# A change to a kernel

A Trainium2 kernel in raw Bass. Each change is traced through the code before it is run; then its result is given, and at the end why.

## The inputs

From the reference program:

~~~python
D_MODEL = 1024
BATCH = 1
SEQ = 256
DEPTH = 2
DEC_BATCH = 8
DEC_SEQ = 8
PAST_LEN = 2048
PAGE_SIZE = 128
N_META = 16
MIX_WIDTH = D_MODEL
POOL_WIDTH = MIX_WIDTH // 2
CONV_WIDTH = MIX_WIDTH - POOL_WIDTH
POOL_WINDOWS = (2, 4, 8, 16)
N_POOL_GROUPS = len(POOL_WINDOWS)
POOL_GROUP = POOL_WIDTH // N_POOL_GROUPS
POOL_BUF = max(POOL_WINDOWS) - 1
CONV_KERNEL = 31
CONV_BUF = CONV_KERNEL - 1
IN_COLS = POOL_WIDTH + 2 * CONV_WIDTH
D_FF = ((8 * D_MODEL // 3 + 255) // 256) * 256
N_EXPERTS = 8
TOP_K = 2
EXPERT_FF = 7 * D_MODEL // 2
N_DENSE = (DEPTH + 1) // 2
N_MOE = DEPTH // 2
RMS_EPS = 1e-6
LN_EPS = 1e-5
kernel_name = 'hybrid_pool_conformer_conv_decoder_step'
_drawn_inputs = setup_inputs
def setup_inputs(seed: int = 0) -> dict:
    key = jax.random.key(seed)
    ks = jax.random.split(key, 24)
    f32 = jnp.float32
    def nrm(k, shape, scale):
        return jax.random.normal(k, shape, f32) * scale
    return {
        'x_prompt': nrm(ks[0], (BATCH, SEQ, D_MODEL), 1.0),
        'x_sample': nrm(ks[1], (DEC_BATCH, DEC_SEQ, D_MODEL), 1.0),
        'state_pool': nrm(ks[2], (DEPTH, DEC_BATCH, POOL_BUF, POOL_WIDTH), 1.0),
        'state_conv': nrm(ks[3], (DEPTH, DEC_BATCH, CONV_BUF, CONV_WIDTH), 0.5),
        'meta_tokens': nrm(ks[4], (N_META, D_MODEL), 1.0),
        'norm1_g': 1.0 + nrm(ks[5], (DEPTH, D_MODEL), 0.02),
        'w_in': nrm(ks[6], (DEPTH, D_MODEL, IN_COLS), D_MODEL ** -0.5),
        'pool_w': nrm(ks[7], (DEPTH, N_POOL_GROUPS, POOL_GROUP, POOL_GROUP), POOL_GROUP ** -0.5),
        'pool_scale': 1.0 + nrm(ks[8], (DEPTH, POOL_WIDTH), 0.02),
        'conv_dw_w': nrm(ks[9], (DEPTH, CONV_KERNEL, CONV_WIDTH), CONV_KERNEL ** -0.5),
        'conv_dw_b': nrm(ks[10], (DEPTH, CONV_WIDTH), 0.02),
        'conv_ln_g': 1.0 + nrm(ks[11], (DEPTH, CONV_WIDTH), 0.02),
        'conv_ln_b': nrm(ks[12], (DEPTH, CONV_WIDTH), 0.02),
        'conv_pw_w': nrm(ks[13], (DEPTH, CONV_WIDTH, CONV_WIDTH), CONV_WIDTH ** -0.5),
        'w_out': nrm(ks[14], (DEPTH, MIX_WIDTH, D_MODEL), MIX_WIDTH ** -0.5),
        'norm2_g': 1.0 + nrm(ks[15], (DEPTH, D_MODEL), 0.02),
        'ffn_w_gate': nrm(ks[16], (N_DENSE, D_MODEL, D_FF), D_MODEL ** -0.5),
        'ffn_w_up': nrm(ks[17], (N_DENSE, D_MODEL, D_FF), D_MODEL ** -0.5),
        'ffn_w_down': nrm(ks[18], (N_DENSE, D_FF, D_MODEL), D_FF ** -0.5),
        'router_w': nrm(ks[19], (N_MOE, D_MODEL, N_EXPERTS), D_MODEL ** -0.5),
        'moe_w_gate': nrm(ks[20], (N_MOE, N_EXPERTS, D_MODEL, EXPERT_FF), D_MODEL ** -0.5),
        'moe_w_up': nrm(ks[21], (N_MOE, N_EXPERTS, D_MODEL, EXPERT_FF), D_MODEL ** -0.5),
        'moe_w_down': nrm(ks[22], (N_MOE, N_EXPERTS, EXPERT_FF, D_MODEL), EXPERT_FF ** -0.5),
        'final_norm_g': 1.0 + nrm(ks[23], (D_MODEL,), 0.02),
    }
def setup_inputs(seed=0):
    import zlib
    import numpy as np
    out = dict(_drawn_inputs(seed))
    spreads = {}
    factors = {}
    for name, (base, spread) in spreads.items():
        noise = np.random.default_rng([zlib.crc32(name.encode()), seed]).standard_normal(out[name].shape)
        drawn = base * np.exp(spread * noise) if base else spread * noise
        out[name] = jnp.asarray(drawn.astype(out[name].dtype))
    for name, factor in factors.items():
        out[name] = (out[name] * factor).astype(out[name].dtype)
    return out
~~~

## The kernel

This version passes the check below. Parts that the changes do not touch are left out, as marked.

~~~python
from contextlib import ExitStack
import concourse.bass as bass
from concourse import mybir
F32 = mybir.dt.float32
F32R = mybir.dt.float32r
I32 = mybir.dt.int32
U32 = mybir.dt.uint32
ALU = mybir.AluOpType
ACT = mybir.ActivationFunctionType
AX = mybir.AxisListType
ds = bass.ds
P = 128
MM_BANKS = 6
# ... lines 14 to 17 left out
def hybrid_trunk(nc, x_prompt, x_sample, state_pool, state_conv, meta_tokens, norm1_g, w_in, pool_w,
# ... lines 19 to 21 left out
    D = x_prompt.shape[2]
# ... lines 23 to 30 left out
    NE = router_w.shape[2]
    EF = moe_w_gate.shape[3]
    KD = D // P
    TP = META + SEQ
    T = TP + DB * DS
    TT = T // 3
    KC = CW // P
    NG = PW // P
# ... lines 39 to 47 left out
    PE_TILES, DVE_TILE = (0, 2, 3), 1
    Y_ORDER = (1, 0, 2, 3)
# ... lines 50 to 56 stand in the diff
    W_AT, D_AT = (0, 1, 2, 5, 6, 11), (3, 4, 7, 8, 9, 10)
    S_POOL_W, S_PW, S_OUT = 12, 13, 14
# ... lines 59 to 80 left out
    GROUP = {}
    def plan(*names):
        for name in names:
            GROUP[name] = len(GROUP)
    plan(*[("x", k) for k in range(KD // 2)], ("params",), *[("x", k) for k in range(KD // 2, KD)])
    for l in range(L):
# ... lines 87 to 91 left out
        plan(*[("win", l, g) for g in POOL_ORDER[2:]], *[("pool", l, g) for g in POOL_ORDER[:2]])
        plan(*[("pw", l, m) for m in range(KC)], *[("pool", l, g) for g in POOL_ORDER[2:]])
        for m in range(KD):
            plan(("wout", l, m))
# ... lines 96 to 101 stand in the diff
            plan(*[("gu", u, i) for u in range(FF // 256) for i in range(4)])
            plan(*[("down", m) for m in range(KD)])
    N_GROUPS = len(GROUP)
    xg = nc.dram_tensor("xg", (CHUNKS * P, D), F32, kind="Internal").ap()
# ... lines 106 to 109 left out
    with ExitStack() as ctx:
        def sem(name):
            return ctx.enter_context(nc.semaphore(name))
        def sb(name, shape, dt=F32, at=ctx):
            return at.enter_context(nc.sbuf_tensor(name, shape, dt))
# ... lines 115 to 118 left out
        ident = sb("ident", [P, P])
        ones = sb("ones", [P, P])
        before = sb("before", [P, P])
# ... lines 122 to 127 left out
        rwg = sb("rwg", [P, KD, NE])
        nt = sb("nt", [P, 3, 4])
        NG1, NG2, PSC, DWB, LNG, LNB = (0, KD), (16, KD), (32, NG), (40, KC), (48, KC), (56, KC)
        def col(l, which, k):
            c = which[0] + l * which[1] + k
            return params[:, c:c + 1]
# ... lines 134 to 169 left out
        moe = ctx
        gb = sb("gb", [TT, 2, D], F32, moe)
        yt = sb("yt", [TT, 3, D], F32, moe)
        hn = sb("hn", [TT, 3, D], F32, moe)
        og = sb("og", [TT, 2, 3, D], F32, moe)
        hs = og[:, 1]
        xg_hi = sb("xg_hi", [P, KD, P], F32R, moe)
        xg_lo = sb("xg_lo", [P, KD, P], F32R, moe)
        act_s = sb("act_s", [P, 512], F32, moe)
# ... lines 179 to 183 left out
        earlier_e = sb("earlier_e", [P, NE, NE], F32, moe)
        extra_base = sb("extra_base", [P, NE], F32, moe)
# ... lines 186 to 188 left out
        top_i = sb("top_i", [TT, 3, 8], U32, moe)
        top_f = sb("top_f", [TT, 3, 2], F32, moe)
# ... lines 191 to 197 stand in the diff
        row_i = sb("row_i", [TT, 3, 2], I32, moe)
        lower = sb("lower", [TT, 2, 3], F32, moe)
        part_gate = sb("part_gate", [TT, 2, 3], F32, moe)
        out_row = sb("out_row", [TT, 2, 3], F32, moe)
        out_row_i = sb("out_row_i", [TT, 2, 3], I32, moe)
        out_gate = sb("out_gate", [TT, 2, 3], F32, moe)
        last_base = sb("last_base", [TT, 1], F32, moe)
        last_pos = sb("last_pos", [TT, 3], F32, moe)
        early_gate = sb("early_gate", [TT, 3], F32, moe)
# ... lines 207 to 210 left out
        cnt = sb("cnt", [P, NE], F32, moe)
        extra = sb("extra", [P, NE], F32, moe)
        before_e = sb("before_e", [P, NE, NE], F32, moe)
        key_e = sb("key_e", [P, NE], F32, moe)
# ... lines 215 to 218 left out
        pick_e = h[:].rearrange("p k t -> p (k t)")[:, 2 * D:2 * D + 12 * NE].rearrange("p (i e) -> p i e", i=6)
        key_sum = sb("key_sum", [P, 1], F32, moe)
        eids_f = sb("eids_f", [P, 8], F32, moe)
        table_load = sb("table_load", [1, 2], F32, moe)
# ... lines 223 to 230 stand in the diff
        LAST_BANKS = [ps[:, i, :] for i in (0, 1, 2, 5, 6, 7)]
        landed = [sem(f"landed{i}") for i in range(RAW)]
        hi_done, lo_done, w_used = sem("hi_done"), sem("lo_done"), sem("w_used")
        mm_done, evac = sem("mm_done"), sem("evac")
        consts = sem("consts")
# ... lines 236 to 253 left out
        packed = sem("packed")
        rw_landed = sem("rw_landed")
# ... lines 256 to 262 stand in the diff
        routed, extra_done = sem("routed"), sem("extra_done")
        top_done, route_step = sem("top_done"), sem("route_step")
        filled, rows_done, x_sent, x_rows, x_in = (
            sem(n) for n in ("filled", "rows_done", "x_sent", "x_rows", "x_in"))
        gather_done, xg_hi_done, xg_lo_done = (sem(n) for n in ("gather_done", "xg_hi_done", "xg_lo_done"))
        g_done, u_done, e_silu, e_f, t_done, ft_hi_done, ft_lo_done, d_done = (
# ... lines 269 to 273 left out
        out_rows_done, y_added = sem("out_rows_done"), sem("y_added")
# ... lines 275 to 332 left out
        def squared(k):
            return scratch[:, k, :] if k < 4 else y_pool[:, k - 4, :]
# ... lines 335 to 387 left out
        def split_hi_dense(act, n):
            r, hi, lo = parts(n, slot_size(n))
            if is_diag(n):
# ... lines 391 to 398 left out
                for j in range(taps):
                    at = (l * KC + c) * TAPS + a + j
                    if k in ACT_DIAG:
                        nc.scalar.activation(hi[:, j * P:(j + 1) * P], ident[:], ACT.Copy,
                                             scale=tap_hi[:, at:at + 1].bitcast(F32)).then_inc(diag_hi_act, 1)
# ... lines 404 to 513 left out
        def _(pool):
            step = [0]
            def link(ins):
                step[0] += 1
                ins.then_inc(pool_step, 1)
                pool.wait_ge(pool_step, step[0])
# ... lines 520 to 544 left out
            def mixer_layer(l):
# ... lines 546 to 560 left out
                pool.sem_inc(ext_zero, 1)
                for g in POOL_ORDER:
# ... lines 563 to 580 left out
                    pool.sem_inc(pooled, 1)
# ... lines 582 to 587 left out
                pool.sem_inc(packed, 1)
                if l == 0:
                    squares(1)
                else:
                    pool.wait_ge(mm_done, GROUP[("pool", 1, POOL_ORDER[-1])] + 1)
                    for i, g in enumerate((norm2_g[1:2, :], final_norm_g.rearrange("(a d) -> a d", a=1))):
                        pool.dma_start(gb[:, i, :], g.broadcast_to([TT, D])
                                       ).then_inc(gb_landed, 16)
# ... lines 596 to 606 left out
            pool.sem_inc(consts, 1)
            def fold(x, out):
                n = 2 * NE
                while n > 2:
# ... lines 611 to 625 stand in the diff
            for t in range(3):
                for k in (0, 1):
                    nc.gpsimd.indirect_dma_start(
                        out=xg, out_offset=bass.IndirectOffsetOnAxis(ap=row_i[:, t, k:k + 1], axis=0),
# ... lines 630 to 636 stand in the diff
            link(nc.gpsimd.memset(key[:, 0, 0:1], 0.0))
            for e in range(1, NE):
# ... lines 639 to 643 left out
            flat = key[:].rearrange("p c e -> p (c e)")
# ... lines 645 to 653 left out
            pool.sem_inc(extra_done, 1)
            def gather_outputs(i, t, done):
# ... lines 656 to 662 stand in the diff
            link(nc.gpsimd.tensor_scalar(early_gate[:], last_pos[:], 0.0, None, ALU.is_lt))
            link(nc.gpsimd.tensor_tensor(early_gate[:], early_gate[:], out_gate[:, 1, :], ALU.mult))
# ... lines 665 to 667 left out
            pool.dma_start(last_bc, last_row.rearrange("(a t) -> a t", a=1).broadcast_to([P, T])).then_inc(last_landed, 16)
# ... lines 669 to 686 left out
        def split_hi_gu(act, i, s):
            r, hi, _ = parts(FFN_BASE + s)
            act.wait_ge(landed[(FFN_BASE + s) % RAW], i * 16 + loads(FFN_BASE + s))
            act.wait_ge(mm_done, i * 12 + (GU0 + 2 * (s - SPLIT + 1)))
            nc.scalar.activation(hi, r, ACT.Copy).then_inc(hi_done, 1)
        def split_lo_gu(dve, i, s):
            r, hi, lo = parts(FFN_BASE + s)
            dve.wait_ge(hi_done, i * 6 + (FFN_BASE + s + 1))
            nc.vector.tensor_tensor(lo, r, hi.bitcast(F32), ALU.subtract).then_inc(lo_done, 1)
        @block.scalar
        def _(act):
# ... lines 698 to 711 left out
            def mixer_layer(l):
                b = MIX_BASE[l]
                if l == 0:
                    split_to(b + W_AT[1])
                    for t, dump in enumerate((y, z, scratch)):
                        flat = dump[0:TT].rearrange("p k t -> p (k t)")[:, 0:D]
# ... lines 718 to 721 left out
                    nc.scalar.activation(tap_hi[:], params[:, 64:], ACT.Copy).then_inc(tap_hi_done, 1)
                split_to(b + W_AT[2])
                split_to(b + D_AT[0])
                def past_rows():
# ... lines 726 to 731 left out
                    for i in (0, 1):
                        act.wait_ge(mm_done, GROUP[("past_conv", l, i)] + 1)
                        nc.scalar.activation(
                            conv_ext[:, 2 * i:2 * i + 2, CSEG:CEXT].rearrange("p g (b t) -> p g b t", b=DB)[:, :, :, 0:CB],
                            ps[:, GROUP[("past_conv", l, i)] % MM_BANKS, 0:2 * DB * CB].rearrange(
                                "p (g b t) -> p g b t", g=2, b=DB), ACT.Copy).then_inc(evac, 1)
                def conv_with_bias(c):
                    act.wait_ge(evac, GROUP[("conv", l, c)])
                    act.wait_ge(mm_done, GROUP[("conv", l, c)] + 1)
                    nc.scalar.activation(y[:, c, 0:TP], ps[:, GROUP[("conv", l, c)] % MM_BANKS, 0:TP], ACT.Identity,
                                         bias=col(l, DWB, c)).then_inc(y_prompt_ready, 1)
                    act.wait_ge(y_prompt_ready, 2 * l + PE_TILES.index(c) + 1)
                    act.sem_inc(evac, 1)
# ... lines 745 to 762 left out
                def pooled_high(g):
                    q = POOL_ORDER.index(g)
                    act.wait_ge(pooled, NG * l + q + 1)
                    nc.scalar.activation(pooled_at(g)[0], y_pool[:, g, :], ACT.Copy).then_inc(pooled_hi, 1)
                def m_high(name, k, scale):
                    act.wait_ge(mm_done, GROUP[name] + 1)
# ... lines 769 to 775 left out
                for c in range(KC):
                    act.wait_ge(ln_centred, KC * l + c + 1)
                    nc.scalar.activation(z[:, c, :], y[:, c, :], ACT.Square).then_inc(ln_sq, 1)
                for c in range(KC):
# ... lines 780 to 784 left out
                    if c == 0:
                        act.wait_ge(mm_done, GROUP[("win", l, 2 * WIN_ORDER[-1] + 1)] + 1)
                    nc.scalar.activation(x_hi[:, c, :], z[:, c, :], ACT.Copy).then_inc(ln_act, 1)
# ... lines 788 to 795 left out
                for g in POOL_ORDER[2:]:
                    m_high(("pool", l, g), g, col(l, PSC, g))
                for s in range(4):
# ... lines 799 to 808 stand in the diff
            for k in range(KD // 2, KD):
                act.wait_ge(evac, GROUP[("x", k)])
                act.wait_ge(mm_done, GROUP[("x", k)] + 1)
                nc.scalar.activation(h[:, k, :], ps[:, GROUP[("x", k)] % MM_BANKS, 0:T], ACT.Copy).then_inc(evac, 1)
            x_hi_parts(0, 0, NG1, range(KD // 2))
            act.wait_ge(landed[0], 16)
            nc.scalar.activation(w_hi[:, 0, half:SLOT], raw[:, 0, half:SLOT], ACT.Copy).then_inc(hi_done, 1)
# ... lines 816 to 842 left out
            def token_squares(dump, tiles, ready, done):
                for t, i in tiles:
                    ready(t, i)
# ... lines 846 to 852 stand in the diff
                                     ).then_inc(evac, 1)
            nc.scalar.activation(table_load[:, 1:2], ones[0:1, 0:1], ACT.Exp)
            act.wait_ge(gap_done, 1)
            nc.scalar.activation(gt[:, :, 1], gt[:, :, 0], ACT.Exp).then_inc(exp_done, 1)
            def gathered_hi(p, i):
                act.wait_ge(gather_done, p * 2 + (i + 1))
                nc.scalar.activation(xg_hi[:, 4 * i:4 * i + 4, :], (X0, X1)[i].rearrange("p (k s) -> p k s", k=4), ACT.Copy
                                     ).then_inc(xg_hi_done, 1)
            def out_copy(p):
                act.wait_ge(d_done, p + 1)
# ... lines 863 to 869 stand in the diff
                        if i == gate_slot(j) + 1:
                            act.wait_ge(g_done, c + 1)
                            act.wait_ge(e_f, c + 1)
                            nc.scalar.activation(act_s[:], G_, ACT.Silu).then_inc(e_silu, 1)
                        if i == turn_slot(j):
                            act.wait_ge(t_done, c + 2)
                            nc.scalar.activation(ft_hi[:, j % 2], T_.rearrange("p (k s) -> p k s", k=4), ACT.Copy
                                                 ).then_inc(ft_hi_done, 1)
                    if i == 0:
                        out_copy(p)
                nc.scalar.activation(table_load[:, 0:1], ones[0:1, 0:1], ACT.Silu)
                for i in range(ES):
                    split_hi_pass(act, p, i)
                    if i < 2:
# ... lines 884 to 890 stand in the diff
            with act.If(n_over > 0):
                with act.Fori(0, n_over) as i:
                    expert_pass(i + NE)
# ... lines 894 to 896 left out
            for i in (0, 1):
                nc.scalar.activation(o_hi[:, 512 * i:512 * (i + 1)], D_[:, i, :], ACT.Copy).then_inc(o_hi_done, 1)
# ... lines 899 to 901 left out
        def _(dve):
            split_to, split_at = splitter(dve, split_lo_dense)
            step = [0]
            def link(ins):
                step[0] += 1
                ins.then_inc(dve_step, 1)
                dve.wait_ge(dve_step, step[0])
            def bank(name):
                return ps[:, GROUP[name] % MM_BANKS, :]
            def made(name):
                dve.wait_ge(mm_done, GROUP[name] + 1)
# ... lines 913 to 922 left out
            def rstd_from_sum(name, n, eps):
                dve.wait_ge(sums_done, SUMS[name] + 1)
                link(nc.vector.tensor_scalar(nrm_a, SUM_BANK, 1.0 / n, eps, ALU.mult, ALU.add))
                dve.sem_inc(sums_read, 1)
                rsqrt(nrm_a, rstd[:], nrm_t, sq)
            def rstd_by_token(name, n, eps):
                if name in SUMS:
                    dve.wait_ge(sums_done, SUMS[name] + 1)
                    link(nc.vector.tensor_scalar(nt[0:TT, :, 0], TOKEN_SUMS, 1.0 / n, eps, ALU.mult, ALU.add))
                    dve.sem_inc(sums_read, 1)
# ... lines 933 to 967 left out
            def mixer_layer(l):
# ... lines 969 to 1123 left out
                for s in range(4):
# ... lines 1125 to 1127 left out
                        nc.vector.tensor_tensor(h[:, m, :], h[:, m, :], bank(("wout", l, m))[:, 0:T], ALU.add
                                                ).then_inc(evac, 1)
                    if l == 1 and m == STATE_AFTER:
                        copy_states(1)
                    if l == 1 and m == HALF_DONE[0]:
                        for t in range(3):
                            made(("htok", t, 0))
                            nc.vector.tensor_copy(yt[:, t, 0:512], bank(("htok", t, 0))[0:TT, :]).then_inc(evac, 1)
                        dve.wait_ge(gb_landed, 32)
                        for t in range(3):
                            dve.wait_ge(evac, GROUP[("htok", t, 0)] + 1)
                            nc.vector.tensor_tensor(hn[:, t, 0:512], yt[:, t, 0:512], gb[:, 0, 0:512], ALU.mult
                                                    ).then_inc(hn_done, 1)
# ... lines 1141 to 1144 left out
                    if l == 0 and s == 1:
                        dve.wait_ge(rw_landed, 16)
                        for k in range(KD):
                            nc.vector.tensor_scalar(rwg[:, k, :], rw[:, k, :], col(1, NG2, k), None, ALU.mult).then_inc(rwg_done, 1)
# ... lines 1149 to 1153 left out
            def gate_up(i, uu, split):
                u = i * 3 + uu
                split(2 * uu + 2)
                for x in (0, 1):
                    dve.wait_ge(mm_done, u * 4 + (GU0 + x + 1))
                    nc.vector.tensor_tensor(gs[:, x, :], gu_bank(uu, x), rstd[:], ALU.mult).then_inc(gate_scaled, 1)
                dve.wait_ge(gate_scaled, u * 2 + 2)
                dve.sem_inc(evac, 2)
                split(2 * uu + 3)
                for x in (0, 1):
                    dve.wait_ge(mm_done, u * 4 + (GU0 + x + 3))
# ... lines 1165 to 1194 left out
            def rstd_tokens():
                link(nc.vector.tensor_tensor(nt[0:TT, :, 3], nt[0:TT, :, 3], nt[0:TT, :, 2], ALU.add))
                link(nc.vector.tensor_scalar(nt[0:TT, :, 0], nt[0:TT, :, 3], 1.0 / D, 1e-6, ALU.mult, ALU.add))
                rsqrt(nt[0:TT, :, 0], nt[0:TT, :, 1], nt[0:TT, :, 2], nt[0:TT, :, 3])
            def over_experts(ap):
# ... lines 1200 to 1206 stand in the diff
            dve.wait_ge(top_done, 3)
            for t in range(3):
                nc.vector.max_index(out=top_i[:, t, :], in_max=top[:, t, :], in_values=lg[:, t, :]).then_inc(top_done, 1)
            dve.wait_ge(top_done, 6)
            link(nc.vector.tensor_copy(top_f[:], top_i[:, :, 0:2]))
            link(nc.vector.tensor_tensor(hot2[:].rearrange("p t k e -> p (t k) e"),
# ... lines 1213 to 1226 stand in the diff
            link(nc.vector.tensor_scalar(pos0[:], pos0[:], -1.0, None, ALU.add))
            for t in range(3):
                nc.vector.tensor_scalar(sel[:, t, :], iota_slot[0:TT, :], pos0[:, t:t + 1], nt[0:TT, t, 1:2],
# ... lines 1230 to 1235 stand in the diff
            dve.sem_inc(d_done, 1)
# ... lines 1237 to 1271 stand in the diff
                                        xg_hi[:, 4 * i:4 * i + 4, :].bitcast(F32), ALU.subtract).then_inc(xg_lo_done, 1)
            def hidden(c):
# ... lines 1274 to 1276 left out
                nc.vector.tensor_tensor(act_f[:], act_s[:], U_, ALU.mult).then_inc(e_f, 1)
            def expert_pass(p):
                def after(i):
                    for j in range(NJ):
                        c = p * NJ + j
                        if i == up_slot(j) + 1:
                            hidden(c)
                        if i == turn_slot(j):
                            dve.wait_ge(ft_hi_done, c + 1)
                            nc.vector.tensor_tensor(ft_lo[:, j % 2], T_.rearrange("p (k s) -> p k s", k=4),
                                                    ft_hi[:, j % 2].bitcast(F32), ALU.subtract).then_inc(ft_lo_done, 1)
                for i in range(ES):
                    split_lo_pass(dve, p, i)
                    if i < 2:
                        gathered_lo(p, i)
                    else:
                        after(i - 2)
            with dve.Fori(0, NE) as p:
                expert_pass(p)
            dve.wait_ge(extra_done, 1)
            n_over = dve.value_load(eids[0:1, 6:7], min_val=0, max_val=5)
            with dve.If(n_over > 0):
                with dve.Fori(0, n_over) as i:
                    expert_pass(i + NE)
                dve.nop()
# ... lines 1302 to 1307 stand in the diff
            for i in (0, 1):
                dve.wait_ge(o_hi_done, i + 1)
# ... lines 1310 to 1329 left out
        def _(pe):
            def bank(name):
                return ps[:, GROUP[name] % MM_BANKS, :]
            def group(name):
                q = GROUP[name]
                if q >= MM_BANKS:
                    pe.wait_ge(evac, q - MM_BANKS + 1)
                return ps[:, q % MM_BANKS, :]
# ... lines 1338 to 1361 left out
            def spread(name, n):
                pe.wait_ge(sums_read, SUMS[name])
                pe.wait_ge(factors_done, n)
                nc.tensor.matmul(SUM_BANK, ones[0:TT, :], spread_in, start=True, stop=True).then_inc(sums_done, 1)
# ... lines 1366 to 1368 left out
            pe.wait_ge(consts, 1)
# ... lines 1370 to 1372 left out
            for k in range(KD):
                if k == KD // 2:
                    pe.wait_ge(par_landed, 16 * 6)
                    out = group(("params",))
                    nc.tensor.transpose(out[:, 0:64], par_rows[:], ident[0:64, 0:64]).then_inc(mm_done, 1)
# ... lines 1378 to 1380 left out
                ins.then_inc(mm_done, 1)
            keep_busy(WARM[1])
            def project(name_of, n, i, ncol, k_ready, between=None):
# ... lines 1384 to 1392 left out
                    ins = mm3(out[:, 0:T], hi[:, k, cols], lo[:, k, cols], x_hi[:, k, :], x_lo[:, k, :],
                              k == 0, k == nk - 1)
# ... lines 1395 to 1400 stand in the diff
                        lambda g: y[:, g, 0:HB * CB],
# ... lines 1402 to 1404 left out
                for i, (_, rows) in enumerate(state_dsts(l)):
# ... lines 1406 to 1408 left out
                    ins.then_inc(mm_done, 1)
            def mixer_layer(l):
# ... lines 1411 to 1417 left out
                if l == 0:
                    outs = [group(("win", 0, 2 * WIN_ORDER[0] + i)) for i in (0, 1)]
                    hi, lo = dense_slot(0, 256)
                    for q in (0, 1):
# ... lines 1422 to 1425 left out
                        for i in (0, 1):
# ... lines 1427 to 1431 left out
                            if q:
                                ins.then_inc(mm_done, 1)
# ... lines 1434 to 1452 left out
                ins.then_inc(mm_done, 1)
# ... lines 1454 to 1471 left out
                for q, c in enumerate(PE_TILES):
# ... lines 1473 to 1477 left out
                    for k, (first, end) in enumerate(DIAG_PARTS[q]):
# ... lines 1479 to 1491 left out
                        ins.then_inc(mm_done if k else w_used, 1)
                def pool_map(g):
# ... lines 1494 to 1497 left out
                    mm3(out[:, 0:T], hi[:, g, :], lo[:, g, :], x[0], x[1], True, True).then_inc(mm_done, 1)
# ... lines 1499 to 1526 left out
                def logits(k):
                    pe.wait_ge(evac, GROUP[("wout", 1, k)] + 1)
                    if k == 0:
                        pe.wait_ge(rwg_done, KD)
# ... lines 1531 to 1543 stand in the diff
                    hi, lo = dense_slot(b + S_OUT + s, 256)
                    for i in (0, 1):
                        out = group(("wout", l, 2 * s + i))
# ... lines 1547 to 1552 left out
                        ins.then_inc(mm_done, 1)
                        if l == 1 and s and i == (0 if s == 3 else 1):
                            for k in (2 * s - 2, 2 * s - 1):
                                logits(k)
                                token_squares(k)
# ... lines 1558 to 1566 stand in the diff
                        i = HALF_DONE.index(m)
                        for t in range(3):
                            out = group(("htok", t, i))
# ... lines 1570 to 1572 left out
                            ins.then_inc(mm_done, 1)
# ... lines 1574 to 1578 left out
            def gate_up(i, uu):
                u = i * 3 + uu
                for s in (0, 1):
                    pe.wait_ge(lo_done, u * 2 + (FFN_BASE + s + 1))
                    hi, lo = dense_slot(FFN_BASE + 2 * uu + s, 256)
                    for x in (0, 1):
                        pe.wait_ge(evac, u * 4 + (GU0 + 2 * s + x - MM_BANKS + 1))
# ... lines 1586 to 1589 left out
                        ins.then_inc(mm_done, 1)
# ... lines 1591 to 1596 left out
            for c, ks in enumerate(DOWN_PARTS):
                outs = [group(("down", 2 * c + i)) for i in (0, 1)]
                k0 = 0
                for part, nk in enumerate(ks):
# ... lines 1601 to 1603 left out
                    for i in (0, 1):
# ... lines 1605 to 1608 left out
                        if part == len(ks) - 1:
                            ins.then_inc(mm_done, 1)
                    if part < len(ks) - 1:
                        ins.then_inc(w_used, 1)
# ... lines 1613 to 1627 stand in the diff
                    at = P * (4 * half + m)
                    for t in range(3):
                        ins = nc.tensor.matmul(out[:, P * m:P * (m + 1)], hn[:, t, at:at + P], sel[:, t, :],
# ... lines 1631 to 1637 left out
            def expert_pass(p):
# ... lines 1639 to 1728 left out
~~~

## The check

Each version is built for the chip and then run in the instruction-level simulator with its race detector on. The run must end, and the outputs must be finite and agree with the reference within bounds. A version can fail by a data race, a semaphore race, a deadlock, NaN or inf, wrong values, a read of memory that it has not written, or a refusal by the build. The simulator fills memory that was never written with NaN and refuses most reads of bytes that still belong to an earlier tile.

## Change 1, to the kernel above

~~~diff
--- before.py
+++ after.py
@@ -50,7 +50,8 @@
     DIAG_TAPS = SLOT // P
     VAR_AT = (6, 5)
     WARM = (12, 10)
-    WARM_ROUTE = 5
+    WARM_ROUTE = 4
+    ROWS_AT = 3
     PE_TAPS = (TAPS, TAPS, TAPS - 1)
     DIAG_PARTS = [[(0, DIAG_TAPS), (DIAG_TAPS, n)] for n in PE_TAPS]
     N_DIAG = 2 * len(PE_TILES)
@@ -96,6 +97,8 @@
             if l == 1 and m == STATE_AFTER:
                 plan(*[("state", l, i) for i in range(5)])
             if l == 1 and m in HALF_DONE:
+                if m == KD - 1:
+                    plan(*[("hn", t) for t in range(3)])
                 plan(*[("htok", t, HALF_DONE.index(m)) for t in range(3)])
         if l == 0:
             plan(*[("state", l, i) for i in range(5)])
@@ -191,7 +194,8 @@
         gt = sb("gt", [TT, 3, 4], F32, moe)
         hot2 = sb("hot2", [TT, 3, 2, NE], F32, moe)
         hot = sb("hot", [TT, 4, NE], F32, moe)
-        prod = sb("prod", [TT, 3, 2, NE], F32, moe)
+        prod = sb("prod", [TT, 6, NE], F32, moe)
+        ranks_sb = sb("ranks_sb", [P, 4, NE], F32, moe)
         rank = sb("rank", [TT, 3, 2], F32, moe)
         jump = sb("jump", [TT, 3, 2], F32, moe)
         row = sb("row", [TT, 3, 2], F32, moe)
@@ -223,8 +227,8 @@
         eids = sb("eids", [P, 8], I32, moe)
         ps = ctx.enter_context(nc.psum_tensor("ps", [P, 8, 512], F32))
         SUM_BANK, TOKEN_SUMS = ps[:, 6, 0:T], ps[0:TT, 7, 0:3]
-        SQUARE_SUMS = ps[0:TT, 6, 4 * NE:4 * NE + 3]
         TAP_BANK, N_TAPS = ps[:, 6, 0:L * KC * TAPS], L * KC * TAPS
+        SQUARE_SUMS = ps[0:TT, 7, 4 * NE:4 * NE + 3]
         G_, U_, T_, X0, X1 = (ps[:, i, :] for i in (0, 1, 2, 5, 6))
         D_ = ps[:, 3:5, :]
         CONV_SUM = ps[:, 7, P:P + TP]
@@ -256,7 +260,9 @@
         gate_scaled, silu_done = sem("gate_scaled"), sem("silu_done")
         f_ready, f_hi_done, f_lo_done = sem("f_ready"), sem("f_hi_done"), sem("f_lo_done")
         state_stored = sem("state_stored")
-        gb_landed, h_sq, token_rstd = sem("gb_landed"), sem("h_sq"), sem("token_rstd")
+        gb_landed, h_sq, gain_done = sem("gb_landed"), sem("h_sq"), sem("gain_done")
+        squares_done, ranks_copied, gates_done, hn_turned = (
+            sem(n) for n in ("squares_done", "ranks_copied", "gates_done", "hn_turned"))
         rwg_done, logits_done, hot_done, ranks_done = sem("rwg_done"), sem("logits_done"), sem("hot_done"), sem("ranks_done")
         gap_done, exp_done, hn_done, hn_scaled = (sem(n) for n in ("gap_done", "exp_done", "hn_done", "hn_scaled"))
         sel_ready = sem("sel_ready")
@@ -611,15 +617,31 @@
                     n //= 2
                     link(nc.gpsimd.tensor_tensor(x[:, :, 0:n], x[:, :, 0:n], x[:, :, n:2 * n], ALU.add))
                 link(nc.gpsimd.tensor_tensor(out, x[:, :, 0], x[:, :, 1], ALU.add))
-            pool.wait_ge(gb_landed, 32)
-            for t in range(3):
-                pool.wait_ge(evac, GROUP[("htok", t, 1)] + 1)
-                nc.gpsimd.tensor_tensor(hn[:, t, 512:1024], yt[:, t, 512:1024], gb[:, 0, 512:1024], ALU.mult
-                                        ).then_inc(hn_done, 1)
-            pool.wait_ge(hn_done, 6)
-            pool.wait_ge(token_rstd, 1)
-            for t in range(3):
-                nc.gpsimd.tensor_scalar(hs[:, t, :], hn[:, t, :], nt[0:TT, t, 1:2], None, ALU.mult).then_inc(hn_scaled, 1)
+            def fold_experts(x, out):
+                for n in (4, 2, 1):
+                    link(nc.gpsimd.tensor_tensor(x[:, :, 0:n], x[:, :, 0:n], x[:, :, n:2 * n], ALU.add))
+                link(nc.gpsimd.tensor_copy(out, x[:, :, 0]))
+            def pick_expert(out, values):
+                link(nc.gpsimd.tensor_tensor(prod[:].rearrange("p (t k) e -> p t k e", t=3), hot2[:], values, ALU.mult))
+                fold_experts(prod, out[:].rearrange("p t k -> p (t k)"))
+            pool.wait_ge(ranks_copied, 1)
+            pick_expert(rank, ranks_sb[0:TT, 0:3].unsqueeze(2).broadcast_to([TT, 3, 2, NE]))
+            link(nc.gpsimd.tensor_copy(cnt[:], ranks_sb[:, 3, :]))
+            for c, out in enumerate((extra, key_e)):
+                link(nc.gpsimd.tensor_scalar(out[:], cnt[:], float(P * (c + 1)), None, ALU.is_gt))
+            link(nc.gpsimd.tensor_tensor(extra[:], extra[:], key_e[:], ALU.add))
+            link(nc.gpsimd.tensor_tensor(before_e[:], extra[:].unsqueeze(1).broadcast_to([P, NE, NE]), earlier_e[:],
+                                         ALU.mult))
+            fold_experts(before_e, key_e[:])
+            link(nc.gpsimd.tensor_scalar(key_e[:], key_e[:], float(P), None, ALU.mult))
+            link(nc.gpsimd.tensor_tensor(key_e[:], key_e[:], extra_base[:], ALU.add))
+            pick_expert(jump, key_e[0:TT].unsqueeze(1).unsqueeze(1).broadcast_to([TT, 3, 2, NE]))
+            link(nc.gpsimd.tensor_scalar(row[:], rank[:], P - 0.5, None, ALU.is_gt))
+            link(nc.gpsimd.tensor_tensor(jump[:], jump[:], row[:], ALU.mult))
+            link(nc.gpsimd.tensor_tensor(jump[:], jump[:], rank[:], ALU.add))
+            link(nc.gpsimd.tensor_scalar(row[:], top_f[:], float(P), None, ALU.mult))
+            link(nc.gpsimd.tensor_tensor(row[:], row[:], jump[:], ALU.add))
+            nc.gpsimd.tensor_copy(row_i[:], row[:]).then_inc(rows_done, 1)
             pool.wait_ge(filled, 16 * (2 * CHUNKS + 1))
             pool.wait_ge(hn_scaled, 3)
             pool.wait_ge(rows_done, 1)
@@ -630,7 +652,6 @@
                         in_=hs[:, t, :], in_offset=None).then_inc(x_sent, 16)
             pool.wait_ge(x_sent, 16 * 6)
             pool.sem_inc(x_rows, 1)
-            pool.wait_ge(routed, 1)
             for c in (0, 1):
                 link(nc.gpsimd.tensor_scalar(over[:, c, :], cnt[:], float(P * (c + 1)), None, ALU.is_gt))
             link(nc.gpsimd.tensor_tensor(n_chunks[:], over[:, 0, :], over[:, 1, :], ALU.add))
@@ -656,7 +677,17 @@
                 nc.gpsimd.indirect_dma_start(
                     out=og[:, i, t, :], out_offset=None, in_=obuf,
                     in_offset=bass.IndirectOffsetOnAxis(ap=out_row_i[:, i, t:t + 1], axis=0)).then_inc(done, 16)
-            pool.wait_ge(out_rows_done, 1)
+            pool.wait_ge(gates_done, 1)
+            link(nc.gpsimd.tensor_tensor(lower[:, 0, :], row[:, :, 0], row[:, :, 1], ALU.is_lt))
+            link(nc.gpsimd.tensor_tensor(lower[:, 1, :], row[:, :, 0], row[:, :, 1], ALU.is_ge))
+            for i, pick_row in enumerate((ALU.min, ALU.max)):
+                link(nc.gpsimd.tensor_tensor(out_row[:, i, :], row[:, :, 0], row[:, :, 1], pick_row))
+                link(nc.gpsimd.tensor_tensor(out_gate[:, i, :], lower[:, i, :], gt[:, :, 2], ALU.mult))
+                link(nc.gpsimd.tensor_tensor(part_gate[:, i, :], lower[:, 1 - i, :], gt[:, :, 3], ALU.mult))
+            link(nc.gpsimd.tensor_tensor(out_gate[:], out_gate[:], part_gate[:], ALU.add))
+            link(nc.gpsimd.tensor_scalar(out_row[:], out_row[:], float(P), None, ALU.add))
+            link(nc.gpsimd.tensor_copy(out_row_i[:], out_row[:]))
+            pool.sem_inc(out_rows_done, 1)
             link(nc.gpsimd.tensor_scalar(last_base[:], eids_f[0:TT, 6:7], -float(P), -float(P * NE), ALU.mult, ALU.add))
             link(nc.gpsimd.tensor_scalar(last_pos[:], out_row[:, 1, :], last_base[:, 0:1], None, ALU.add))
             pool.dma_start(last_row.rearrange("(p t) -> p t", p=TT), last_pos[:]).then_inc(last_sent, 16)
@@ -799,10 +830,14 @@
                     split_to(b + S_OUT + 2 + s)
                     if l == 0:
                         x_hi_parts(1, 0, NG2, (2 * s, 2 * s + 1))
-                    else:
-                        for k in (2 * s, 2 * s + 1):
-                            act.wait_ge(evac, GROUP[("wout", 1, k)] + 1)
-                            nc.scalar.activation(squared(k), h[:, k, :], ACT.Square).then_inc(h_sq, 1)
+                        continue
+                    if s == 0:
+                        for k in range(4):
+                            nc.scalar.activation(act_s[:, P * k:P * (k + 1)], ident[:], ACT.Copy, scale=col(1, NG2, 4 + k)
+                                                 ).then_inc(gain_done, 1)
+                    for k in (2 * s, 2 * s + 1):
+                        act.wait_ge(evac, GROUP[("wout", 1, k)] + 1)
+                        nc.scalar.activation(squared(k), h[:, k, :], ACT.Square).then_inc(h_sq, 1)
             half = SLOT // 2
             act.wait_ge(half_landed, 16)
             nc.scalar.activation(w_hi[:, 0, 0:half], raw[:, 0, 0:half], ACT.Copy).then_inc(half_hi_done, 1)
@@ -846,7 +881,13 @@
                     q = 3 * i + t
                     nc.scalar.activation(dump[:, q // 2, 512 * (q % 2):512 * (q % 2 + 1)], yt[:, t, 512 * i:512 * (i + 1)], ACT.Square,
                                          accum_out=nt[0:TT, t, 2 + i:3 + i]).then_inc(done, 1)
-            act.wait_ge(evac, GROUP[("htok", 0, 1)])
+            act.wait_ge(evac, GROUP[("hn", 0)])
+            for t in range(3):
+                act.wait_ge(mm_done, GROUP[("hn", t)] + 1)
+                nc.scalar.activation(hn[:, t, 512:1024], ps[0:TT, GROUP[("hn", t)] % MM_BANKS, :], ACT.Copy
+                                     ).then_inc(hn_turned, 1)
+                act.wait_ge(hn_turned, t + 1)
+                act.sem_inc(evac, 1)
             for t in range(3):
                 act.wait_ge(mm_done, GROUP[("htok", t, 1)] + 1)
                 nc.scalar.activation(yt[:, t, 512:1024], ps[0:TT, GROUP[("htok", t, 1)] % MM_BANKS, :], ACT.Copy
@@ -863,7 +904,7 @@
                 act.wait_ge(o_stored, p * 16 + 16)
                 for i in (0, 1):
                     nc.scalar.activation(o[:, 512 * i:512 * (i + 1)], D_[:, i, :], ACT.Copy).then_inc(o_done, 1)
-            def expert_pass(p):
+            def expert_pass(p, rows_at=None):
                 def after(i):
                     for j in range(NJ):
                         c = p * NJ + j
@@ -884,7 +925,13 @@
                         gathered_hi(p, i)
                     else:
                         after(i - 2)
-            with act.Fori(0, NE) as p:
+                    if i == rows_at:
+                        act.wait_ge(hn_done, 3)
+                        for t in range(3):
+                            nc.scalar.activation(hs[:, t, :], hn[:, t, :], ACT.Copy, scale=nt[0:TT, t, 1:2]
+                                                 ).then_inc(hn_scaled, 1)
+            expert_pass(0, ROWS_AT)
+            with act.Fori(1, NE) as p:
                 expert_pass(p)
             act.wait_ge(extra_done, 1)
             n_over = act.value_load(eids[0:1, 6:7], min_val=0, max_val=5)
@@ -1200,7 +1247,6 @@
                 return ap.unsqueeze(2).broadcast_to([TT, 3, NE])
             nc.vector.memset(hot[:, 3, :], 0.0).then_inc(hot_done, 1)
             dve.wait_ge(logits_done, 1)
-            link(nc.vector.tensor_scalar(nt[0:TT, :, 0], SQUARE_SUMS, 1.0 / D, 1e-6, ALU.mult, ALU.add))
             lg = ps[0:TT, 6, 0:3 * NE].rearrange("p (t e) -> p t e", t=3)
             for t in range(3):
                 nc.vector.max(out=top[:, t, :], in_=lg[:, t, :]).then_inc(top_done, 1)
@@ -1213,14 +1259,11 @@
                                          iota_e[0:TT].unsqueeze(1).broadcast_to([TT, 6, NE]),
                                          top_f[:].rearrange("p t k -> p (t k)").unsqueeze(2).broadcast_to([TT, 6, NE]),
                                          ALU.is_equal))
+            dve.wait_ge(squares_done, 1)
+            link(nc.vector.tensor_scalar(nt[0:TT, :, 0], SQUARE_SUMS, 1.0 / D, 1e-6, ALU.mult, ALU.add))
             nc.vector.tensor_tensor(hot[:, 0:3], hot2[:, :, 0, :], hot2[:, :, 1, :], ALU.add).then_inc(hot_done, 1)
             dve.wait_ge(hot_done, 2)
             rsqrt(nt[0:TT, :, 0], nt[0:TT, :, 1], nt[0:TT, :, 2], nt[0:TT, :, 3])
-            dve.sem_inc(token_rstd, 1)
-            def pick_expert(out, values):
-                link(nc.vector.tensor_tensor(prod[:], hot2[:], values, ALU.mult))
-                link(nc.vector.tensor_reduce(out[:].rearrange("p t k -> p (t k)"),
-                                             prod[:].rearrange("p t k e -> p (t k) e"), AX.X, ALU.add))
             dve.wait_ge(ranks_done, 1)
             link(nc.vector.scalar_tensor_tensor(pos0[:], ps[0:TT, 7, 0:3 * NE].rearrange("p (t e) -> p t e", t=3)[:, :, 0],
                                                 1.0, hot[:, 0:3, 0], ALU.add, ALU.mult))
@@ -1230,6 +1273,7 @@
                                         ALU.is_equal, ALU.mult).then_inc(sel_ready, 1)
             link(nc.vector.tensor_tensor(gt[:, :, 0], top[:, :, 1], top[:, :, 0], ALU.subtract))
             nc.vector.tensor_tensor(gt[:, :, 0], gt[:, :, 0], nt[0:TT, :, 1], ALU.mult).then_inc(gap_done, 1)
+            nc.vector.tensor_copy(ranks_sb[:].rearrange("p t e -> p (t e)"), ps[:, 7, 0:4 * NE]).then_inc(ranks_copied, 1)
             dve.wait_ge(evac, N_GROUPS)
             nc.vector.memset(D_, 0.0).then_inc(route_step, 1)
             dve.wait_ge(route_step, 1)
@@ -1237,35 +1281,10 @@
             dve.sem_inc(o_stored, 16)
             for s in (e_silu, e_f, t_done, ft_lo_done):
                 dve.sem_inc(s, 1)
-            pick_expert(rank, ps[0:TT, 7, 0:3 * NE].rearrange("p (t e) -> p t e", t=3).unsqueeze(2)
-                        .broadcast_to([TT, 3, 2, NE]))
-            link(nc.vector.tensor_copy(cnt[:], ps[:, 7, 3 * NE:4 * NE]))
-            link(nc.vector.tensor_scalar(extra[:], cnt[:], float(P), None, ALU.is_gt))
-            link(nc.vector.scalar_tensor_tensor(extra[:], cnt[:], float(2 * P), extra[:], ALU.is_gt, ALU.add))
-            dve.wait_ge(consts, 2)
-            link(nc.vector.tensor_tensor(before_e[:], extra[:].unsqueeze(1).broadcast_to([P, NE, NE]), earlier_e[:],
-                                         ALU.mult))
-            link(nc.vector.tensor_reduce(key_e[:], before_e[:], AX.X, ALU.add))
-            link(nc.vector.scalar_tensor_tensor(key_e[:], key_e[:], float(P), extra_base[:], ALU.mult, ALU.add))
-            pick_expert(jump, key_e[0:TT].unsqueeze(1).unsqueeze(1).broadcast_to([TT, 3, 2, NE]))
-            link(nc.vector.scalar_tensor_tensor(jump[:], rank[:], P - 0.5, jump[:], ALU.is_gt, ALU.mult))
-            link(nc.vector.scalar_tensor_tensor(row[:], top_f[:], float(P), rank[:], ALU.mult, ALU.add))
-            link(nc.vector.tensor_tensor(row[:], row[:], jump[:], ALU.add))
-            nc.vector.tensor_copy(row_i[:], row[:]).then_inc(rows_done, 1)
-            dve.sem_inc(routed, 1)
             dve.wait_ge(exp_done, 1)
             link(nc.vector.tensor_scalar(gt[:, :, 2], gt[:, :, 1], 1.0, None, ALU.add))
             link(nc.vector.reciprocal(gt[:, :, 2], gt[:, :, 2]))
-            link(nc.vector.tensor_tensor(gt[:, :, 3], gt[:, :, 1], gt[:, :, 2], ALU.mult))
-            link(nc.vector.tensor_tensor(lower[:, 0, :], row[:, :, 0], row[:, :, 1], ALU.is_lt))
-            link(nc.vector.tensor_tensor(lower[:, 1, :], row[:, :, 0], row[:, :, 1], ALU.is_ge))
-            for i, pick_row in enumerate((ALU.min, ALU.max)):
-                link(nc.vector.tensor_tensor(out_row[:, i, :], row[:, :, 0], row[:, :, 1], pick_row))
-                link(nc.vector.tensor_tensor(out_gate[:, i, :], lower[:, i, :], gt[:, :, 2], ALU.mult))
-                link(nc.vector.tensor_tensor(part_gate[:, i, :], lower[:, 1 - i, :], gt[:, :, 3], ALU.mult))
-            link(nc.vector.tensor_tensor(out_gate[:], out_gate[:], part_gate[:], ALU.add))
-            link(nc.vector.tensor_scalar(out_row[:], out_row[:], float(P), None, ALU.add))
-            nc.vector.tensor_copy(out_row_i[:], out_row[:]).then_inc(out_rows_done, 1)
+            nc.vector.tensor_tensor(gt[:, :, 3], gt[:, :, 1], gt[:, :, 2], ALU.mult).then_inc(gates_done, 1)
             def gathered_lo(p, i):
                 dve.wait_ge(xg_hi_done, p * 2 + (i + 1))
                 nc.vector.tensor_tensor(xg_lo[:, 4 * i:4 * i + 4, :], (X0, X1)[i].rearrange("p (k s) -> p k s", k=4),
@@ -1302,6 +1321,7 @@
             n_pass = n_over + NE
             dve.wait_ge(og_early, 96)
             dve.wait_ge(sel_t_done, 1)
+            dve.wait_ge(out_rows_done, 1)
             for t in range(3):
                 nc.vector.scalar_tensor_tensor(yt[:, t, :], og[:, 0, t, :], out_gate[:, 0, t:t + 1], yt[:, t, :],
                                                ALU.mult, ALU.add).then_inc(y_added, 1)
@@ -1395,6 +1415,14 @@
                 ins.then_inc(mm_done, 1)
             def split_ready(n):
                 pe.wait_ge(lo_done, n + 1)
+            def ranks():
+                pe.wait_ge(hot_done, 2)
+                flat = hot[:].rearrange("p t e -> p (t e)")
+                nc.tensor.matmul(ps[:, 7, 0:4 * NE], before[0:TT, :], flat, start=True, stop=False)
+                for t in range(3):
+                    ins = nc.tensor.matmul(ps[:, 7, NE * (t + 1):4 * NE].rearrange("p (u e) -> p u e", e=NE), ones[0:TT, :],
+                                           hot[:, t, :].unsqueeze(1).broadcast_to([TT, 3 - t, NE]), start=False, stop=t == 2)
+                ins.then_inc(ranks_done, 1)
             def turn_states(l):
                 pe.wait_ge(packed, l + 1)
                 srcs = [lambda g: z[:, g, 0:DB * PB],
@@ -1531,13 +1559,13 @@
                         pe.wait_ge(sums_read, SUMS[("spread var", 1)] + 1)
                     for t in range(3):
                         ins = nc.tensor.matmul(ps[0:TT, 6, NE * t:NE * (t + 1)], h[:, k, TT * t:TT * (t + 1)],
-                                               rwg[:, k, :], start=(k == 0 and t == 0), stop=False)
+                                               rwg[:, k, :], start=(k == 0 and t == 0), stop=(k == KD - 1 and t == 2))
                     return ins
                 def token_squares(k):
                     pe.wait_ge(h_sq, k + 1)
                     for t in range(3):
                         ins = nc.tensor.matmul(SQUARE_SUMS[:, t:t + 1], squared(k)[:, TT * t:TT * (t + 1)],
-                                               ones[:, 0:1], start=False, stop=(k == KD - 1 and t == 2))
+                                               ones[:, 0:1], start=(k == 0 and t == 0), stop=(k == KD - 1 and t == 2))
                     return ins
                 for s in range(4):
                     split_ready(b + S_OUT + s)
@@ -1558,9 +1586,17 @@
                     m = 2 * s + 1
                     if l == 1 and m == KD - 1:
                         logits(KD - 2)
-                        logits(KD - 1)
+                        logits(KD - 1).then_inc(logits_done, 1)
                         token_squares(KD - 2)
-                        token_squares(KD - 1).then_inc(logits_done, 1)
+                        token_squares(KD - 1).then_inc(squares_done, 1)
+                        pe.wait_ge(gain_done, 4)
+                        for t in range(3):
+                            out = group(("hn", t))
+                            for k in range(4):
+                                ins = nc.tensor.matmul(out[0:TT, P * k:P * (k + 1)], h[:, 4 + k, TT * t:TT * (t + 1)],
+                                                       act_s[:, P * k:P * (k + 1)], start=True, stop=True)
+                            ins.then_inc(mm_done, 1)
+                        ranks()
                     if l == 1 and m == STATE_AFTER:
                         turn_states(1)
                     if l == 1 and m in HALF_DONE:
@@ -1613,15 +1649,9 @@
                     k0 += nk
                     n += 1
             mixer_layer(1)
-            pe.wait_ge(hot_done, 2)
-            flat = hot[:].rearrange("p t e -> p (t e)")
-            nc.tensor.matmul(ps[:, 7, 0:4 * NE], before[0:TT, :], flat, start=True, stop=False)
-            for t in range(3):
-                ins = nc.tensor.matmul(ps[:, 7, NE * (t + 1):4 * NE].rearrange("p (u e) -> p u e", e=NE), ones[0:TT, :],
-                                       hot[:, t, :].unsqueeze(1).broadcast_to([TT, 3 - t, NE]), start=False, stop=t == 2)
-            ins.then_inc(ranks_done, 1)
             keep_busy(WARM_ROUTE, 6)
-            pe.wait_ge(hn_done, 6)
+            pe.wait_ge(hn_done, 3)
+            pe.wait_ge(hn_turned, 3)
             pe.wait_ge(sel_ready, 3)
             for half, out in enumerate((X0, X1)):
                 for m in range(4):
~~~

### Trace

**Step 1. The hunks in order.**
- Constants: `WARM_ROUTE` becomes 4 and `ROWS_AT = 3` is new.
- Plan: three `("hn", t)` groups come before `("htok", t, 1)`.
- Buffers: `prod` is reshaped to [TT,6,NE]; `ranks_sb` [P,4,NE] is new (128 bytes per partition).
- `SQUARE_SUMS` moves from bank 6 to bank 7, columns 32 to 34.
- Semaphores: `token_rstd` goes; `gain_done`, `squares_done`, `ranks_copied`, `gates_done`, `hn_turned` come.
- Pool: the `hn` and `hs` products go; rank, jump and row arithmetic comes in, then output rows and gates. The `routed` wait goes.
- ACT: builds gain diagonals in `act_s`, evacuates `hn`, and makes `hs` inside an unrolled pass 0; its loop starts at 1.
- DVE: squares are read later, `ranks_sb` is copied, and the routing arithmetic leaves. A wait on `out_rows_done` is added.
- PE: logits and squares become two groups, hn matmuls are added, `ranks()` moves earlier, and the last waits become `hn_done` 3 and `hn_turned` 3.

**Step 2. Do the accumulation groups survive?** Bank 6: logits start at k=0,t=0 and stop at k=7,t=2. The t=1,2 writes find cleared bits and overwrite. Squares do likewise in bank 7: the start at k=0,t=0 clears the bank, k=1 adds, and k=7 ends it. `ranks()` starts in bank 7 and clears those bits, but only after the squares are complete. The last earlier bank-7 reader is the token-sums path feeding "spread var"; `logits(0)` waits on `sums_read` for that spread and precedes `token_squares(0)`. The default bank of `keep_busy` is left out; no call is printed inside the group.

**Step 3. Can PE and DVE meet in bank 6 or 7?** `logits_done` fires on logits(7), and DVE then reads bank 6 while PE writes bank 7 squares. DVE reads `SQUARE_SUMS` after `squares_done`, under `link`, and only then issues the second `hot_done` increment. `ranks()` waits `hot_done` 2, so its bank-7 write follows that read. `keep_busy(WARM_ROUTE, 6)` follows `ranks()`, by which time `max` and `max_index` have finished (`top_done` 6). DVE's `pos0` and `ranks_sb` reads follow `ranks_done`. No overlap is found.

**Step 4. Is the hn matmul right?** T = 272+64 = 336 and TT = 112. Stationary `h[:, 4+k, 112t:112t+112]` is 128×112; moving `act_s[:, 128k:...]` is ident scaled per partition by params column 16+8+4+k, which is norm2_g[1] for feature 128(4+k)+p. The output is token by feature times gain, four disjoint blocks of one 2 KiB bank, each `start=True`; nothing accumulates across them, so the clears are harmless. `gain_done` gets 4 increments and PE waits 4. All of `h` is final: `logits(7)` waited on the last wout evacuation. The next printed writer of `act_s` is Silu on ACT, after ACT saw mm_done for hn 2.

**Step 5. Evac arithmetic.** With q0 = GROUP[hn 0], ACT waits evac q0, copies t=0, waits `hn_turned` 1, and raises evac to q0+1; t=2 ends at q0+3 = GROUP[htok 0,1]. The three htok copies end at N_GROUPS. PE's `group(("hn",2))` wants evac q0-3, already met. `group(("htok",2,1))` at q0+5 wants evac q0, also met. No cycle appears: `ranks()` needs DVE hot work, which depends only on logits and squares.

**Step 6. PE formerly waited for `hn_done` 6, which implied the htok evacuations. May X0 (bank 5) now overwrite an htok bank that ACT still reads?** `hn_turned` 3 covers only hn. The banks need N_GROUPS mod 6. Printed groups: x and params 9; each layer 10+8; layer 1 adds 5+3+3+3; layer 0 adds 5+44+8. That makes 116, plus twice the left-out groups of a layer. Printed names imply 10 other win, 3 conv and 2 past_conv. A past-pool group (120 columns times 4 fits one bank) would make 16, but its plan line is left out. With 16, N = 148, mod 6 = 4: hn in banks 4, 5, 0 and htok in banks 1, 2, 3. Bank 5 then belongs to hn 1, covered by `hn_turned`. With 15, htok 0 would sit in bank 5 and race. The count of 16 is the likelier, so this closes conditionally. For banks 1 to 4, DVE raises `e_silu`, `e_f`, `t_done` only after `wait_ge(evac, N_GROUPS)`.

**Step 7. Pool arithmetic.** `ranks_copied` follows links on `hot2` and `top_f`, so both are visible. All operands are SBUF. `prod` viewed as t,k,e has three free dims. The fold runs 4, 2, 1: columns 0:4 += 4:8, 0:2 += 2:4, 0 += 1. For `before_e` the output is [P,8]. extra = (cnt>128)+(cnt>256); `key_e` is borrowed, then rewritten. row = 128·expert + rank + jump·(rank>127.5), as before. Each step before the `row_i` copy is linked, and Pool waits `rows_done` after that copy, so Q7 cores are ordered too. `earlier_e` and `extra_base` were guarded by Pool's own `consts`, hence made on Pool; their lines are left out. `pick_e` aliases `h`, but Pool is past `hn_scaled` 3, which ACT raises after `gather_done`, and PE's htok transposes complete before that.

**Step 8. Output rows.** `gt` 2 is linked and `gt` 3 carries `gates_done`; Pool waits it. `row` is intact after `row_i`. `out_row_i` is linked before the gathers, and `pool.sem_inc(out_rows_done, 1)` follows a link. DVE waits it before reading `out_gate`. `routed` now has no increment; its only printed wait is removed too.

**Step 9. hs and a possible deadlock.** ACT at i=3 of pass 0 needs `hn_done` 3: exactly three increments, from DVE's first half. The second half is its own, waited through `hn_turned`. `nt[...,1]` is ordered by `gap_done`, issued after rsqrt. Pool waits `hn_scaled` 3, then scatters; later gathers into `og[:,1]` follow `x_sent` 96. Pass 0 obtains X from `sel` matmuls, so its own X does not need `x_rows`. Up to i=3, ACT needs split slots, `gather_done`, `g_done` 1 from PE, and `e_f` and `d_done`/`o_stored`, which DVE seeds. Whether the weight queue waits on `x_rows` ahead of slot 3 is left out. `Fori(1, NE)` plus the unrolled 0 gives eight passes; count expressions accept p=0.

**Step 10. Weighing.** No certain fault appears in the printed lines. The riskiest new access is PE's write of X0 in bank 5 without an htok evacuation wait; `pe.wait_ge(hn_turned, 3)` closes it if bank 5 holds hn 1, as the likely count gives. Second is the unseen load queue around `x_rows`. The forecast is a pass, with a PSUM race as the main alternative.

Verdict before the run: it passes the check (chance of passing: 79 in 100).

### Result

The version was refused by the build.

~~~text
AssertionError: tensor_tensor on nc.gpsimd: is_lt with in0 dt.float32, in1 dt.float32 and out dt.float32 has no Pool-engine datapath: with a floating-point out the Pool engine runs only pow, or add, subtract and mult on floating-point inputs (neuron-cc: NCC_IBIR766 "the Pool engine only supports pow/add/subtract/mult for float TensorTensor", or NCC_IXCG966 / NCC_IXCG083 when in0 is a 32- or 64-bit integer); use nc.vector.tensor_tensor
  line 1756, in kernel: hybrid_trunk(nc, *args)
  line 519, in hybrid_trunk: @block.gpsimd
  line 681, in _: link(nc.gpsimd.tensor_tensor(lower[:, 0, :], row[:, :, 0], row[:, :, 1], ALU.is_lt))
~~~

## Trying a fix

The build refuses line 681, `lower[:, 0, :]` with `ALU.is_lt` on `nc.gpsimd`: for a float output, Pool's two-tensor form supports only pow, or add, subtract and mult on float inputs. Change 1 moved the output-row arithmetic from `nc.vector`. Step 8 checked its ordering, not its operations. The next line's `is_ge` and the loop's `ALU.min` and `ALU.max` would meet the same refusal; the other two-tensor calls moved to Pool use add or mult. A repair has to supply both masks and both ordered rows with permitted operations. Returning them to DVE would undo the move. Subtracting the rows and comparing the difference with 0.0 in `tensor_scalar`, as `early_gate` already does, gives the mask; mask times difference, added to one row or subtracted from the other, gives minimum and maximum.

~~~diff
--- before.py
+++ after.py
@@ -679,8 +679,11 @@
                     in_offset=bass.IndirectOffsetOnAxis(ap=out_row_i[:, i, t:t + 1], axis=0)).then_inc(done, 16)
             pool.wait_ge(gates_done, 1)
-            link(nc.gpsimd.tensor_tensor(lower[:, 0, :], row[:, :, 0], row[:, :, 1], ALU.is_lt))
-            link(nc.gpsimd.tensor_tensor(lower[:, 1, :], row[:, :, 0], row[:, :, 1], ALU.is_ge))
-            for i, pick_row in enumerate((ALU.min, ALU.max)):
-                link(nc.gpsimd.tensor_tensor(out_row[:, i, :], row[:, :, 0], row[:, :, 1], pick_row))
+            link(nc.gpsimd.tensor_tensor(out_row[:, 0, :], row[:, :, 0], row[:, :, 1], ALU.subtract))
+            link(nc.gpsimd.tensor_scalar(lower[:, 0, :], out_row[:, 0, :], 0.0, None, ALU.is_lt))
+            link(nc.gpsimd.tensor_scalar(lower[:, 1, :], lower[:, 0, :], -1.0, 1.0, ALU.mult, ALU.add))
+            link(nc.gpsimd.tensor_tensor(part_gate[:, 0, :], lower[:, 0, :], out_row[:, 0, :], ALU.mult))
+            link(nc.gpsimd.tensor_tensor(out_row[:, 0, :], row[:, :, 1], part_gate[:, 0, :], ALU.add))
+            link(nc.gpsimd.tensor_tensor(out_row[:, 1, :], row[:, :, 0], part_gate[:, 0, :], ALU.subtract))
+            for i in (0, 1):
                 link(nc.gpsimd.tensor_tensor(out_gate[:, i, :], lower[:, i, :], gt[:, :, 2], ALU.mult))
                 link(nc.gpsimd.tensor_tensor(part_gate[:, i, :], lower[:, 1 - i, :], gt[:, :, 3], ALU.mult))
~~~

All four refused operations are gone; the comparison and the mult-add pair use `tensor_scalar` forms that Pool already runs. Rows are small whole numbers, so the float arithmetic is exact, and `link` orders every reuse of `out_row` and `part_gate`. No buffer or external count changes. The refusal came before the ACT, DVE and PE blocks were built, so a hidden fault remains possible, chiefly the bank of `X0` against an `htok` copy. A pass is more likely than not. Chance of passing: 73 in 100.

The patched version failed with a data race.

~~~text
RaceCondition: Single-core race (core 0)
WRITE(act_s) without proper synchronization with prior op READ(pool_ext) which is Pool instruction #138, but this WRITE is only synchronized with Pool instructions through #133.
Prior Instruction I-1163 :  PL TensorCopy wait:S[pool_step]>=121 out=[dt.float32@z_set+672:[[1344, 128], [1, 120]]] in=[dt.float32@pool_ext_set+1237:[[1884, 128], [23, 8], [1, 15]]]  update:S[pool_step]++1
Current Instruction I-2237 : ACT Activation out=[dt.float32@act_s_set:[[512, 128], [1, 128]]] in=[dt.float32@ident_set:[[128, 128], [1, 128]], 0, dt.float32@params_set+28:[[312, 128], [1, 1]], 0] func=ActivationFunctionType.Copy  update:S[gain_done]++1
~~~

### A second try, on top of the first

The first fault is gone: the kernel now builds, and a race that the refusal hid shows. ACT's I-2237 writes `act_s` columns 0 to 127 with scale params+28, which is `col(1, NG2, 4)`: change 1's first gain diagonal. Pool #138 reads `pool_ext` into `z`; ACT is ordered only behind #133. The two buffers likely share bytes, their placement being left out. In the printed code `act_s` was first written in the expert passes; change 1 also writes it at `s == 0` in layer 1, with no wait on Pool. A repair can order the diagonals after Pool's packing, which `packed` at 2 marks. Waiting at `s == 0` might hold back wout work that the packing needs; at `s == 3`, after the squares, PE still waits on `gain_done`, and state turning has likely passed.

~~~diff
--- before.py
+++ after.py
@@ -835,11 +835,12 @@
                         x_hi_parts(1, 0, NG2, (2 * s, 2 * s + 1))
                         continue
-                    if s == 0:
+                    for k in (2 * s, 2 * s + 1):
+                        act.wait_ge(evac, GROUP[("wout", 1, k)] + 1)
+                        nc.scalar.activation(squared(k), h[:, k, :], ACT.Square).then_inc(h_sq, 1)
+                    if s == 3:
+                        act.wait_ge(packed, 2)
                         for k in range(4):
                             nc.scalar.activation(act_s[:, P * k:P * (k + 1)], ident[:], ACT.Copy, scale=col(1, NG2, 4 + k)
                                                  ).then_inc(gain_done, 1)
-                    for k in (2 * s, 2 * s + 1):
-                        act.wait_ge(evac, GROUP[("wout", 1, k)] + 1)
-                        nc.scalar.activation(squared(k), h[:, k, :], ACT.Square).then_inc(h_sq, 1)
             half = SLOT // 2
             act.wait_ge(half_landed, 16)
~~~

Pool raises `packed` once per layer, so 2 means that layer 1's packing is over, provided its left-out copies are linked as #138 is. The wait follows the last wout evacuation, so no cycle is expected; `gain_done` still reaches 4 after `h_sq` reaches 8, as PE asks. Risks are another sharer of `act_s` or `hn`, and later parts the race stopped short of: the bank of `X0`, and the load queue around `x_rows`. A pass is somewhat likelier than not. Chance of passing: 70 in 100.

The patched version passed the check.

The run confirms that the patched version builds and is clean of both faults in the simulator; it was not run on a chip. The two patches cure them: the first uses permitted operations, and in the second the write comes after the last wout evacuation as well as the wait on `packed`. It gives up building the diagonals before the squares; neither the move nor the wait was tested alone. The race message shows that the bytes are shared, but the choice of `s == 3` and the linking of the packing copies rested on left-out lines. "All four refused operations" is too wide: the build stopped at the first, `is_lt`, and the message's list excludes the other three as well.

## Why change 1 failed

Two rules decide the case. The first is the message's own list of floating-point operations for Pool's two-tensor form. Before the change these comparisons, minimum and maximum ran on `nc.vector`, which that list does not bind.

The second is that a buffer's first writer must be ordered after the earlier users of the same bytes, whatever name they used. The race message makes the overlap plain by setting a write under one buffer's name against a read under another's. Engines run in parallel unless a semaphore joins them, as the Trainium skill's architecture overview says. Before the change the earliest printed write of `act_s` was the Silu of the expert passes, which waits `g_done`.

On a chip. The build refuses this version, so no program exists and nothing reaches a chip.

The trace in hindsight. Step 7 says of the moved Pool arithmetic "All operands are SBUF", and step 8 follows `row`, `gt` and `out_row_i`. Step 7 checked the operands' memory and the free dims of `prod`, not which operations Pool runs, and step 8 did not raise legality at all. The printed code held a warning: the other printed Pool `tensor_tensor` calls use `ALU.mult` or `ALU.add`, while compares such as `ALU.is_gt` go through `tensor_scalar` against a constant.

Step 4 looked only forward in `act_s`, to "the next printed writer", and not back to earlier users of its bytes. Step 7 had noticed one alias, `pick_e` on `h`, and the code prints another, `hs = og[:, 1]`; the placement of `act_s` is left out, so the race was a question to raise, not a fact to read off.

Step 10's "No certain fault appears in the printed lines" is therefore false: the refused instruction is printed. The forecast and its named alternative, a PSUM race, both missed.

Step 6 calls a count of 16 likelier, yet it rests on left-out plan lines. The patched version leaves the waits behind its bank 5 suspicion as they were and passed the race detector, which is no proof of the count.

To carry over. When float32 arithmetic moves from `nc.vector` to `nc.gpsimd`, check the ALU operation of each `tensor_tensor` as well as its operands' memory: the message allows only pow, add, subtract and mult, so two-tensor compares, min and max need another form. When a buffer gets an earlier first write, look back for users of the same bytes under other names, and see that the write is ordered after them.
